# A change to a kernel

A Trainium2 kernel in Tile for eight cores. Each change is traced through the code before it is run; then its result is given, and at the end why.

## The inputs

From the reference program:

~~~python
D_MODEL = 1024
BATCH = 1
SEQ = 256
DEPTH = 1
DEC_BATCH = 1
DEC_SEQ = 256
PAST_LEN = 128
GRID_W = 64
NA_HEADS = 8
NA_HEAD_DIM = 64
NA_WIDTH = NA_HEADS * NA_HEAD_DIM
NA_ROWS = 8
NA_COLS = 16
NA_KEY_COLS = 2 * NA_COLS
SG_WIDTH = 512
SG_GROUPS = 4
SG_GROUP_DIM = SG_WIDTH // SG_GROUPS
SG_CHUNK = 128
CV_WIDTH = 512
CV_KERNEL = 31
IN_WIDTH = 3 * NA_WIDTH + 2 * SG_WIDTH + 2 * CV_WIDTH
SPLIT_POINTS = (NA_WIDTH, 2 * NA_WIDTH, 3 * NA_WIDTH, 3 * NA_WIDTH + SG_WIDTH,
                3 * NA_WIDTH + 2 * SG_WIDTH, 3 * NA_WIDTH + 2 * SG_WIDTH + CV_WIDTH)
N_BRANCH = 3
N_EXPERTS = 16
N_GROUPS = 4
EXPERTS_PER_GROUP = N_EXPERTS // N_GROUPS
TOP_K = 2
EXPERT_FF = 512
ALPHA = (2 * DEPTH) ** 0.25
BETA = (8 * DEPTH) ** -0.25
LN_EPS = 1e-5
NEG_INF = -1e30
kernel_name = "hybrid_na_sgmlp_conv_moe_encoder"
~~~

The reference program's inputs, by name, type and shape, before any split over the cores:

~~~text
x_prompt: bfloat16 [1, 256, 1024]
x_sample: bfloat16 [1, 256, 1024]
emb_ln_g: bfloat16 [1024]
emb_ln_b: bfloat16 [1024]
w_in: bfloat16 [1, 1024, 3584]
b_in: bfloat16 [1, 3584]
w_gate: bfloat16 [1, 1024, 3072]
b_gate: bfloat16 [1, 3072]
rpb: bfloat16 [1, 8, 15, 31]
w_a_o: bfloat16 [1, 512, 1024]
sg_ln_g: bfloat16 [1, 512]
sg_ln_b: bfloat16 [1, 512]
w_s: bfloat16 [1, 4, 128, 128]
b_s: bfloat16 [1, 4, 128]
w_b_o: bfloat16 [1, 512, 1024]
conv_w: bfloat16 [1, 31, 512]
conv_b: bfloat16 [1, 512]
cv_ln_g: bfloat16 [1, 512]
cv_ln_b: bfloat16 [1, 512]
w_c_o: bfloat16 [1, 512, 1024]
w_o: bfloat16 [1, 1024, 1024]
b_o: bfloat16 [1, 1024]
ln1_g: bfloat16 [1, 1024]
ln1_b: bfloat16 [1, 1024]
w_router: bfloat16 [1024, 16]
b_router: bfloat16 [16]
w_e1: bfloat16 [1, 16, 1024, 512]
w_e3: bfloat16 [1, 16, 1024, 512]
w_e2: bfloat16 [1, 16, 512, 1024]
ln2_g: bfloat16 [1, 1024]
ln2_b: bfloat16 [1, 1024]
~~~

## The kernel

This version passes the check below. Parts that the changes do not touch are left out, as marked.

~~~python
import numpy as np
import ml_dtypes
import concourse.bass as bass
import concourse.tile as tile
from concourse import mybir
from concourse.libnrt import (
    PhysicalAddress,
    get_dma_mask_from_physical,
    logical_to_physical_core_id,
)
from concourse.kernels.custom_comms.operand import DstId, remote_transfer
BF = mybir.dt.bfloat16
F32 = mybir.dt.float32
F16 = mybir.dt.float16
U32 = mybir.dt.uint32
ACT = mybir.ActivationFunctionType
ALU = mybir.AluOpType
AX = mybir.AxisListType
ENG = mybir.EngineType
ALPHA = 2.0 ** 0.25
EPS = 1e-5
NEG = -1e30
# ... lines 23 to 42 left out
def routes(arm, targets, per):
    src = arm.pa.phys
# ... lines 45 to 52 left out
    for j in order:
        free = reach[j] & ~taken
# ... lines 55 to 57 left out
        for e in mine:
            taken |= 1 << e
    return [(PhysicalAddress.from_phys(phys[j]), masks[j]) for j in range(len(targets))]
def mask_of(engines):
    return sum(1 << e for e in engines)
def kernel(tc, ins, outs):
    nc = tc.nc
    pe, dve, act, pool, sp = nc.tensor, nc.vector, nc.scalar, nc.gpsimd, nc.sync
    def w(name):
        return ins[name]
    cb = np.zeros((128, 768), np.float32)
    cb[:, 0:128] = np.eye(128)
    cb[:, 128:256] = np.arange(1, 129)[None, :]
    for tp in range(64):
        for t in range(128):
            cb[tp, 256 + t] = 1.0 if tp < t % 64 else 0.0
    cb[:, 384:512] = 1.0
    cc_, kk_ = np.meshgrid(63 - np.arange(128) % 64, np.arange(64), indexing="ij")
    start = np.clip(cc_ - 8, 0, 48)
    cb[:, 512:576] = np.where((kk_ >= start) & (kk_ < start + 16), 0.0, NEG)
    for p_ in range(128):
        cb[p_, 576 + 63 - p_ % 64] = 1.0
    const_bf = nc.inline_tensor(cb.astype(ml_dtypes.bfloat16), name="const_bf")
    cf = np.zeros((128, 216), np.float32)
    p, q = np.meshgrid(np.arange(128), np.arange(128), indexing="ij")
    cf[:, 0:128] = np.where(p % 64 == q % 64, 0.5, 0.0)
    cf[:, 128:144] = np.arange(16)[None, :]
    pairs = [(0, 1), (1, 2), (2, 3), (0, 2), (1, 3), (0, 3)]
    cf[:, 144:168] = np.arange(24)[None, :]
    cf[:, 168:192] = [4 * g + a for g in range(4) for a, _ in pairs]
    cf[:, 192:216] = [4 * g + b for g in range(4) for _, b in pairs]
    const_f = nc.inline_tensor(cf.astype(ml_dtypes.bfloat16), name="const_f")
    with (
        tc.sbuf_pool(name="sb", bufs=1) as sb,
        tc.psum_pool(name="psA", bufs=6) as psA,
        tc.psum_pool(name="psB", bufs=2) as psB,
    ):
        _n = [0]
        def t(shape, dt=BF, name=None, tag=""):
            _n[0] += 1
            return sb.tile(shape, dt, name=f"{name or 't'}_{_n[0]}", tag=tag)
        def ps(shape, dt=F32, pl=None):
            _n[0] += 1
            return (pl or psA).tile(shape, dt, name=f"ps_{_n[0]}", tag="ps")
        SR = t([128, 8, 8], F32, "SR")
# ... lines 103 to 118 left out
            sems=16,
        ) as cc:
            s_t, s_c, s_a, s_m, s_x, s_g, s_y0, s_y1, s_f0, s_f1, s_x2, s_y2, s_n, s_z, s_h0, s_h1 = cc.sems
            with tc.manual_schedule():
                CB = t([128, 768], BF, "CB")
                CFb = t([128, 216], BF, "CFb")
                CF = t([128, 216], F32, "CF")
                idf = t([128, 128], F32, "idf")
                onf = t([128, 128], F32, "onf")
                eps3 = t([128, 3], F32, "eps3")
                ident = CB[:, 0:128]
                iota1 = CB[:, 128:256]
                trid = CB[:, 256:384]
                ones = CB[:, 384:512]
                maskn = CB[:, 512:576]
                flip = CB[:, 576:640]
                identf, onesf = idf[:], onf[:]
                pairavg = CF[:, 0:128]
                eidx = CF[:, 128:144]
                pidx = CF[:, 144:168]
# ... lines 139 to 141 left out
                W = {n: t([128, 8, 128], BF, "W" + n, "W" + n) for n in ("q", "k", "v", "u", "s", "a", "g")}
                Wgt = [t([128, 8, 256], BF, f"Wgt{b}", f"Wgt{b}") for b in range(3)]
                RE = t([16, 128], BF, "RE")
                RA = t([39, 128], BF, "RA")
                RB = t([11, 128], BF, "RB")
                RC = t([16, 128], BF, "RC")
                ROWS = t([14, 512], BF, "ROWS")
                T7 = t([128, 7, 64], BF, "T7")
                xo = t([128, 512], BF, "xo")
                wsr = t([128, 128], BF, "wsr")
                Wx = {n: t([128, 4, 256], BF, "Wx" + n, "Wx" + n) for n in "cba"}
                WO = big[:].rearrange("p (k f) -> p k f", k=8)
# ... lines 154 to 158 left out
                def row(name, width=128):
                    a = w(name)
                    a = a[0] if len(a.shape) == 2 else a[:]
                    return a.rearrange("(k p) -> k p", p=width)
                def load_wo(c):
                    sp.dma_start(
                        out=WO[:, 2 * c : 2 * c + 2, :],
                        in_=w("w_o")[0, 256 * c : 256 * c + 256, :].rearrange("(k p) f -> p k f", p=128),
                    )
                names = ("emb_ln_g", "emb_ln_b", "b_o", "ln1_g", "ln1_b", "ln2_g", "ln2_b")
                col = {"q": 0, "k": 512, "v": 1024, "u": 1536, "s": 2048, "a": 2560, "g": 3072}
                def load_row(n):
                    j = names.index(n)
                    sp.dma_start(out=ROWS[2 * j : 2 * j + 2, :], in_=row(n, 512))
                for arm in tc.SwitchCoreId([ENG.SP], n=128):
# ... lines 174 to 176 left out
                    def load_w(n):
                        c0 = col[n] + 128 * i
                        sp.dma_start(
                            out=W[n][:],
                            in_=w("w_in")[0, :, c0 : c0 + 128].rearrange("(k p) f -> p k f", p=128),
                        )
                    def load_t7(h):
                        base = w("rpb")[0, h, 4:11, :]
                        sp.dma_start(
                            out=T7[64 * h : 64 * h + 64, :, :],
                            in_=bass.AP(
                                tensor=base.tensor, offset=base.offset - 48, ap=[[1, 64], [31, 7], [1, 64]]
                            ),
                        )
                    def load_bgate(br):
                        c0 = br * 1024 + 256 * i
                        sp.dma_start(
                            out=RB[2 * br : 2 * br + 2, :],
                            in_=w("b_gate")[0, c0 : c0 + 256].rearrange("(m p) -> m p", p=128),
                        )
                    def load_rb(r_, n):
                        sp.dma_start(out=RB[r_ : r_ + 1, :], in_=w(n)[0] if n == "b_s" else w(n)[:, :])
                    def load_wgt(br):
                        c0 = br * 1024 + 256 * i
                        sp.dma_start(
                            out=Wgt[br][:],
                            in_=w("w_gate")[0, :, c0 : c0 + 256].rearrange("(k p) f -> p k f", p=128),
                        )
                    def load_xo(h):
                        sp.dma_start(
                            out=xo[h * 64 : h * 64 + 64, :],
                            in_=xb[0, 64 * i : 64 * i + 64, h * 512 : h * 512 + 512],
                        )
# ... lines 210 to 242 left out
                    load_wgt(2)
                    load_row("emb_ln_g")
                    load_row("emb_ln_b")
                def load_e(tiles, name, e):
                    sp.dma_start(out=tiles[e][:], in_=w(name)[0, e].rearrange("(k p) f -> p k f", p=128))
                def hold(dst, src):
                    pool.tensor_copy(dst, src)
                mhalf = t([128, 4], F32, "mhalf")
                hp = t([128, 286], F16, "hp")
                wz = t([128, 128], BF, "wz")
                dve.memset(wz[:], 0.0)
                pool.memset(mhalf[:], -0.5)
                none8 = t([128, 8], F32, "none8")
                pool.memset(none8[:], -1.0)
                pool.memset(hp[:], 0.0)
                mkb = t([128, 9, 2], BF, "mkb")
                pool.memset(mkb[:], 0.0)
                pool.memset(onf[:], 1.0)
                pool.memset(eps3[:], 0.0)
                pool.memset(eps3[:, 1:2], EPS)
                def rstd_of(var_ap, n):
                    ve = t([128, n], F32, "ve")
                    dve.tensor_scalar(ve[:], var_ap, EPS, None, op0=ALU.add)
                    r = t([128, n], F32, "rstd")
                    pool.tensor_tensor(r[:], ve[:], mhalf[:, 0:n], op=ALU.pow)
                    return r
                def pick(lo, n, rows):
                    return ident[0:rows, lo : lo + 1].broadcast_to([rows, n])
                def warm(n, wide=False):
                    pw = ps([128, 512])
                    for _ in range(n):
                        if wide:
                            pe.matmul(pw[:], lhsT=wz[:], rhs=CB[:, 0:512], start=True, stop=True)
                        else:
                            pe.matmul(pw[:, 0:128], lhsT=wz[:], rhs=wz[:], start=True, stop=True)
                def proj(n):
                    o = ps([128, 256])
                    for j, k in enumerate((0, 1, 5, 2, 6, 3, 7, 4)):
                        pe.matmul(o[:], lhsT=W[n][:, k, :], rhs=xT[:, k, :], start=(j == 0), stop=(j == 7))
                    return o
                def proj_tok(n, r_):
                    o = ps([128, 2, 128])
                    for T in range(2):
                        pe.matmul(o[:, T, :], lhsT=pick(r_, 128, 39), rhs=RA[:], start=True, stop=False)
                        for k in range(8):
                            pe.matmul(
                                o[:, T, :], lhsT=xT[:, k, T * 128 : T * 128 + 128], rhs=W[n][:, k, :],
                                start=False, stop=(k == 7),
                            )
                    return o
                def send_quad(src, dst, sem):
                    for arm in tc.SwitchCoreId([ENG.Pool], n=128):
                        me = arm.logical % 8
                        q0 = me // 4 * 4
                        cc.remote_dma_fused(
                            [
                                remote_transfer(
                                    dst_ids=[DstId(rid=pa.rid, pnc=pa.pnc)],
                                    dma_engine_mask=mask_of(en),
                                    remote_sem=sem.sem,
                                    src=src(j),
                                    dst=dst[:, me % 4, :],
                                )
                                for j, (pa, en) in enumerate(routes(arm, [q0 + j for j in range(4)], 4))
                            ]
                        )
                    cc.wait_inc(sem, 16, acquire=[dst[:]])
                def hs_a(sts):
                    m3 = t([128, 3], F32)
                    dve.bn_aggr(m3[:, 0:2], sts)
                    dve.scalar_tensor_tensor(
                        m3[:, 1:2], m3[:, 0:1], m3[:, 0:1], m3[:, 1:2], op0=ALU.mult, op1=ALU.add
                    )
                    dve.tensor_scalar(m3[:, 2:3], m3[:, 0:1], -1.0, None, op0=ALU.mult)
                    return m3
                def hs_b(m3):
                    pm = ps([128, 3], F32, psB)
                    pe.matmul(pm[:], lhsT=pairavg, rhs=m3[:], start=True, stop=True)
                    mm = t([128, 3], F32)
                    dve.tensor_tensor(mm[:], pm[:], eps3[:], op=ALU.add)
                    return mm
                def hs_c(mm):
                    ve = t([128, 1], F32)
                    dve.scalar_tensor_tensor(
                        ve[:], mm[:, 0:1], mm[:, 2:3], mm[:, 1:2], op0=ALU.mult, op1=ALU.add
                    )
                    r = t([128, 1], F32)
                    pool.tensor_tensor(r[:], ve[:], mhalf[:, 0:1], op=ALU.pow)
                    return r
                hv = {}
                def spread(n, scale=1.0):
                    j = names.index(n)
                    ph = ps([128, 512], F32, psB)
                    for h in range(2):
                        pe.matmul(
                            ph[64 * h : 64 * h + 64, :], lhsT=pick(2 * j + h, 64, 14), rhs=ROWS[:],
                            start=True, stop=True,
                        )
                    hv[n] = t([128, 512], F32, n, f"hv{j % 5}")
                    act.activation(hv[n][:], ph[:], ACT.Copy, scale=scale)
                warm(48)
                ident16 = t([128, 128], F16, "ident16")
                xT = t([128, 8, 256], F16, "xT", "xT")
                xh = [t([128, 1024], F16, f"xh{T}", f"xh{T}") for T in range(2)]
                act.copy(ident16[:], ident)
                pce = ps([128, 16], BF, psB)
                pe.transpose(pce[:], RE[:], ident[0:16, 0:16])
                emb = t([128, 16], F32, "emb")
                act.copy(emb[:], pce[:])
                embg, embb = emb[:, 0:8], emb[:, 8:16]
                st0 = [t([128, 2, 6], F32) for _ in range(2)]
                mv0 = [t([128, 2], F32) for _ in range(2)]
                def x_stats(T, h):
                    dve.bn_stats(st0[T][:, h, :], xin[T][:, h * 512 : h * 512 + 512])
                def x_rstd(T):
                    dve.bn_aggr(mv0[T][:], st0[T][:])
                    return rstd_of(mv0[T][:, 1:2], 1)
                def x_norm(T, r):
                    dve.tensor_scalar(
                        xh[T][:], xin[T][:], mv0[T][:, 0:1], r[:], op0=ALU.subtract, op1=ALU.mult
                    )
# ... lines 364 to 366 left out
                def x_transpose(T):
                    ts = slice(T * 128, T * 128 + 128)
                    for k in (4, 5, 6, 7, 0, 1, 2, 3) if T == 0 else (0, 1, 2, 3, 5, 6, 7, 4):
                        if k < 4:
                            dst = tpA[:, k, ts]
                        elif T == 0:
                            dst = tpB[0][:, k - 4, :]
                        else:
                            dst = tpD[:] if k == 4 else tpB[1][:, k - 5, :]
                        pe.transpose(dst, xh[T][:, k * 128 : k * 128 + 128], ident16[:])
                def x_drain_act(T):
                    for k in range(4 + T, 8):
                        act.activation(
                            xT[:, k, T * 128 : T * 128 + 128], tpB[T][:, k - 4 - T, :], ACT.Identity,
                            bias=embb[:, k : k + 1], scale=embg[:, k : k + 1],
                        )
                def x_drain_dve():
                    for k in range(5):
                        dve.tensor_scalar(
                            xT[:, k, :] if k < 4 else xT[:, k, 128:256], tpA[:, k, :] if k < 4 else tpD[:],
                            embg[:, k : k + 1], embb[:, k : k + 1], op0=ALU.mult, op1=ALU.add,
                        )
# ... lines 389 to 398 left out
                PA = t([128, 39], F32, "PA")
# ... lines 400 to 413 left out
                NP = 19
# ... lines 415 to 447 left out
                ST = t([128, 4, 2], F32, "ST")
                def own_stats(j, src):
                    st = t([128, 6], F32)
                    dve.bn_stats(st[:], src)
                    return lambda: dve.bn_aggr(ST[:, j, :], st[:])
# ... lines 453 to 500 left out
                def load_x(m):
                    sp.dma_start(out=Wx[m][:], in_=w(f"w_{m}_o")[0].rearrange("(s p) f -> p s f", p=128))
# ... lines 503 to 511 left out
                for T in range(2):
                    act.copy(cvr[:, T], pc[T][:])
                tg = t([128, 3, 2, 256], F16, "tg")
                def gate_mm(br, m):
                    pz = ps([128, 256])
                    for k in range(8):
                        pe.matmul(
                            pz[:], lhsT=Wgt[br][:, k, m * 128 : m * 128 + 128], rhs=xT[:, k, :],
                            start=(k == 0), stop=(k == 7),
                        )
                    j = br * 2 + m
                    return lambda: act.activation(
                        tg[:, br, m, :], pz[:], ACT.Tanh, bias=PH[:, j : j + 1], scale=0.5
                    )
                g20 = gate_mm(2, 0)
                pcb = ps([128, 11], BF, psB)
                pe.transpose(pcb[:], RB[:], ident[0:11, 0:11])
                PB = t([128, 11], F32, "PB")
                act.copy(PB[:], pcb[:])
                sgbp = ps([128, 128], F32, psB)
                pe.matmul(sgbp[:], lhsT=pick(9, 128, 11), rhs=RB[:], start=True, stop=True)
                sgbB = t([128, 128], BF, "sgbB")
                act.copy(sgbB[:], sgbp[:])
                st = t([128, 6], F32)
                act.copy(CF[:], CFb[:])
                dve.bn_stats(st[:], xo[:])
                m3x = hs_a(st[:])
                kT = t([128, 256], F16, "kT")
                dve.tensor_scalar(kT[:], pk[:], bcf[:, 1:2], None, op0=ALU.add)
                scs = {}
                def scores(T):
                    both = [(slice(h * 64, h * 64 + 64), ps([128, 256])) for h in range(2)]
                    for rr in range(2):
                        r0 = 3 - 2 * T - rr
                        for hs, s_ in both:
                            pe.matmul(
                                s_[64 * rr : 64 * rr + 64, :], lhsT=flip[hs, :],
                                rhs=T7[hs, r0 : r0 + 4, :].rearrange("p r c -> p (r c)"),
                                start=True, stop=False,
                            )
                    for h, (hs, s_) in enumerate(both):
                        pe.matmul(
                            s_[:], lhsT=qT[hs, T * 128 : T * 128 + 128], rhs=kT[hs, :],
                            start=False, stop=True,
                        )
                        scs[T, h] = s_
                P_ = {}
                rsum = t([128, 4], F32, "rsum")
                def soft(T, h):
                    s_ = scs[T, h]
                    nm = t([128, 1], F32)
                    dve.tensor_reduce(nm[:], s_[:], axis=AX.X, op=ALU.max, negate=True)
                    Pe = t([128, 256], F16)
                    j = TH.index((T, h))
                    act.activation(
                        Pe[:], s_[:], ACT.Exp, bias=nm[:], scale=1.0, accum_out=rsum[:, j : j + 1]
                    )
                    P_[T, h] = Pe
                TH = [(0, 0), (0, 1), (1, 0), (1, 1)]
                for T in range(2):
                    scores(T)
                PH = t([128, 8], F32, "PH")
# ... lines 574 to 593 left out
                RR = t([128, 128], F32, "RR")
# ... lines 595 to 644 left out
                def normalise(h):
                    dve.reciprocal(rinv[:, 2 * h : 2 * h + 2], rsum[:, 2 * h : 2 * h + 2])
                    for j in (2 * h, 2 * h + 1):
                        Pb[TH[j]] = t([128, 256], F16)
                        dve.tensor_scalar(Pb[TH[j]][:], P_[TH[j]][:], rinv[:, j : j + 1], None, op0=ALU.mult)
# ... lines 650 to 657 left out
                for T in range(2):
# ... lines 659 to 664 left out
                    PT = t([128, 2, 2, 128], F16)
# ... lines 666 to 694 left out
                for br, F, n in ((2, 0, "c"), (1, 256, "b"), (0, None, "a")):
                    for m in range(2):
                        pb = ps([128, 256])
                        for s in range(4):
                            pe.matmul(
                                pb[:], lhsT=Wx[n][:, s, m * 128 : m * 128 + 128],
                                rhs=Fa[:, s, :] if F is None else Fcs[:, s, F : F + 256],
                                start=(s == 0), stop=(s == 3),
                            )
# ... lines 704 to 707 left out
                        elif br == 1:
                            pool.tensor_tensor(acc[m][:], o[:], acc[m][:], op=ALU.add)
                        else:
                            prod[m] = o
                for m in range(2):
# ... lines 713 to 716 left out
                        op=ALU.add,
                    )
                send_quad(lambda j: mg[:, j, :], mgr, s_m)
                hold(E1w[0][0:1, 0, 0:1], mg[0:1, 0, 0:1])
                load_e(E1w, "w_e1", 0)
                hold(E3w[0][0:1, 0, 0:1], mg[0:1, 0, 0:1])
                load_e(E3w, "w_e3", 0)
                for n in names[0:3]:
                    spread(n, 1.0 if n == "b_o" else ALPHA)
                mo_mm = hs_b(m3x)
                ro = hs_c(mo_mm)
                bb = t([128, 512], F32, "bb", "bb")
                xg_ = t([128, 512], F32, "xg_", "xg_")
                dve.scalar_tensor_tensor(
                    xg_[:], xo[:], mo_mm[:, 0:1], hv["emb_ln_g"][:], op0=ALU.subtract, op1=ALU.mult
                )
                dve.tensor_tensor(bb[:], hv["emb_ln_b"][:], hv["b_o"][:], op=ALU.add)
                xnA = t([128, 512], F32, "xn", "xn")
                dve.scalar_tensor_tensor(xnA[:], xg_[:], ro[:], bb[:], op0=ALU.mult, op1=ALU.add)
                pcc = ps([128, 16], BF, psB)
                pe.transpose(pcc[:], RC[:], ident[0:16, 0:16])
                PC = t([128, 16], F32, "PC")
                act.copy(PC[:], pcc[:])
                wrg = t([128, 8, 16], F32, "wrg")
                wrb = t([128, 8, 16], F32, "wrb")
                pool.tensor_tensor(
                    wrg[:], wr[:], PC[:, 0:8].unsqueeze(2).broadcast_to([128, 8, 16]), op=ALU.mult
                )
                pool.tensor_tensor(
                    wrb[:], wr[:], PC[:, 8:16].unsqueeze(2).broadcast_to([128, 8, 16]), op=ALU.mult
                )
                wsum = t([128, 2, 16], F32, "wsum")
                for j, wt in enumerate((wrg, wrb)):
                    dve.tensor_reduce(wsum[:, j, :], wt[:].rearrange("p k e -> p e k"), axis=AX.X, op=ALU.add)
                warm(13)
                y1 = t([128, 512], F32, "y1", "Wq")
                st1 = t([128, 2, 6], F32, "st1")
                y1T = t([128, 4, 128], F32, "y1T", "Wv")
                for n in range(2):
                    ns = slice(n * 256, n * 256 + 256)
                    py = ps([128, 256])
                    for k in range(8):
                        for h in range(2):
                            pe.matmul(
                                py[64 * h : 64 * h + 64, :], lhsT=mgr[:, k // 2, k % 2 * 64 : k % 2 * 64 + 64],
                                rhs=WO[:, k, h * 512 + n * 256 : h * 512 + n * 256 + 256],
                                start=(k == 0), stop=(k == 7),
                            )
                    dve.scalar_tensor_tensor(y1[:, ns], py[:], 0.5, xnA[:, ns], op0=ALU.mult, op1=ALU.add)
                    dve.bn_stats(st1[:, n, :], y1[:, ns])
                m3 = hs_a(st1[:])
                for n in range(2):
                    ptr = ps([128, 2, 128])
                    for c in range(2):
                        pe.transpose(ptr[:, c, :], y1[:, (2 * n + c) * 128 : (2 * n + c) * 128 + 128], identf)
                    act.copy(y1T[:, 2 * n : 2 * n + 2, :], ptr[:])
                    if n == 0:
                        pcs = ps([128, 32], F32, psB)
                        pe.matmul(pcs[:], lhsT=onesf, rhs=wsum[:].rearrange("p a b -> p (a b)"), start=True, stop=True)
                        c10 = t([128, 2, 16], F32, "c10")
                        act.copy(c10[:].rearrange("p a b -> p (a b)"), pcs[:])
                pl = psB.tile([128, 16], F32, name="plog", tag="ps")
                def logits(n):
                    for c in (2 * n, 2 * n + 1):
                        for h in range(2):
                            for d in range(2):
                                pe.matmul(
                                    pl[64 * d : 64 * d + 64, :], lhsT=y1T[:, c, h * 64 : h * 64 + 64],
                                    rhs=wrg[:, h * 4 + c, :],
                                    start=(c == 0 and h == 0), stop=(c == 3 and h == 1),
                                )
                logits(0)
                warm(4)
                mm1 = hs_b(m3)
                m1 = mm1[:, 0:1]
                r1 = hs_c(mm1)
                def send_x(n):
                    yc = t([128, 256], F16, f"yc{n}")
                    dve.tensor_scalar(
                        yc[:], y1[:, n * 256 : n * 256 + 256], m1, r1[:], op0=ALU.subtract, op1=ALU.mult
                    )
                    sem = (s_x, s_x2)[n]
                    inc = cc.remote_dma_broadcast_einops(xa[n][:], yc[:], remote_sem=sem, repeat="R p f -> S p R f")
                    cc.wait_inc(sem, inc, acquire=[xa[n][:]])
                logits(1)
                warm(4, True)
                lt = t([128, 16], F32, "lt")
                dve.scalar_tensor_tensor(lt[:], c10[:, 0, :], m1, pl[:], op0=ALU.mult, op1=ALU.subtract)
                nl = t([128, 16], F32, "nl")
                dve.scalar_tensor_tensor(nl[:], lt[:], r1[:], c10[:, 1, :], op0=ALU.mult, op1=ALU.subtract)
                ex = t([128, 16], F32, "ex")
                act.activation(ex[:], nl[:], ACT.Exp)
                send_x(0)
                sg = t([128, 16], F32, "sg")
                for n in names[3:5]:
                    spread(n, ALPHA)
                    warm(6 if n == names[4] else 4, True)
                dve.tensor_scalar(sg[:], ex[:], 1.0, None, op0=ALU.add)
                dve.reciprocal(sg[:], sg[:])
                sbt = t([128, 4, 4], F32, "sbt")
                dve.tensor_tensor(sbt[:].rearrange("p a b -> p (a b)"), sg[:], brt[:], op=ALU.add)
# ... lines 818 to 936 left out
                for e in range(2):
# ... lines 938 to 951 left out
                    dve.scalar_tensor_tensor(sl[:], th[:], 1.0, p1[:], op0=ALU.add, op1=ALU.mult)
                    hT = t([128, 4, 128], BF, "hT", f"hT{e}")
                    dve.tensor_tensor(hT[:], sl[:], p3[:], op=ALU.mult)
                    hTs.append(hT)
                    if e == 0:
                        z1 = t([128, 512], F32, "z1", "Wk")
                        dve.scalar_tensor_tensor(z1[:], y1[:], m1, hv["ln1_g"][:], op0=ALU.subtract, op1=ALU.mult)
                        x1 = t([128, 512], F32, "x1", "Wu")
                        dve.scalar_tensor_tensor(x1[:], z1[:], r1[:], hv["ln1_b"][:], op0=ALU.mult, op1=ALU.add)
                pieces = ((0, 256), (256, 128), (384, 128))
                def second(n, e):
                    lo, wd = pieces[n]
                    pY = ps([128, 2, wd])
                    for m in range(4):
                        pe.matmul(
                            pY[:], lhsT=hTs[e][:, m, :],
                            rhs=E2w[e][:, m, :].rearrange("p (h f) -> p h f", h=2)[:, :, lo : lo + wd],
                            start=(m == 0), stop=(m == 3),
                        )
                    if e == 0:
                        dve.tensor_copy(Yt[:, e, :, lo : lo + wd], pY[:])
                    else:
                        act.copy(Yt[:, e, :, lo : lo + wd], pY[:])
                def combine(n):
                    lo, wd = pieces[n]
                    yp = t([128, 8, wd], BF, f"yp{n}", ("Wgt0", "Wxc", "Wxb")[n])
                    q = 512 // wd
                    for j, S in enumerate(range(0, 8, q)):
                        pm = ps([128, q, wd])
                        for s in range(q):
                            for e in range(2):
                                for h in range(2):
                                    pe.matmul(
                                        pm[64 * h : 64 * h + 64, s, :],
                                        lhsT=PTm[:, e, (S + s) * 64 : (S + s) * 64 + 64],
                                        rhs=Yt[:, e, h, lo : lo + wd], start=(e == 0), stop=(e == 1),
                                    )
                        if j % 2 == 0:
                            dve.tensor_copy(yp[:, S : S + q, :], pm[:])
                        else:
                            act.copy(yp[:, S : S + q, :], pm[:])
                    sem = (s_y0, s_y1, s_y2)[n]
                    inc = cc.remote_dma_broadcast_einops(
                        yr[n], yp[:], remote_sem=sem, rearrange="R p S f -> S p R f"
                    )
                    cc.wait_inc(sem, inc, acquire=[yr[n]])
                y2 = t([128, 512], F32, "y2", "Ws")
                sts = t([128, 3, 6], F32, "sts")
                def collect(n):
                    lo, wd = pieces[n]
                    cs = slice(lo, lo + wd)
                    py2 = ps([128, wd])
                    for R in range(8):
                        pe.matmul(py2[:], lhsT=ident, rhs=yr[n][:, R, :], start=(R == 0), stop=(R == 7))
                    dve.scalar_tensor_tensor(
                        y2[:, cs], py2[:], 1.0, x1[:, cs], op0=ALU.mult, op1=ALU.add
                    )
                    dve.bn_stats(sts[:, n, :], y2[:, cs])
                second(0, 0)
                second(0, 1)
                second(1, 0)
                second(2, 0)
                combine(0)
                second(1, 1)
                second(2, 1)
                combine(1)
                combine(2)
                warm(8)
                for n in range(3):
                    collect(n)
                def norm2(y, stats, tz, to):
                    m3 = hs_a(stats)
                    warm(6)
                    mm = hs_b(m3)
                    r = hs_c(mm)
                    z = t([128, 512], F32, "z2", tz)
                    dve.scalar_tensor_tensor(
                        z[:], y[:], mm[:, 0:1], hv["ln2_g"][:], op0=ALU.subtract, op1=ALU.mult
                    )
                    ob = t([128, 512], BF, "ob", to)
                    dve.scalar_tensor_tensor(ob[:], z[:], r[:], hv["ln2_b"][:], op0=ALU.mult, op1=ALU.add)
                    return ob
                def send_out(ob, dst, sems):
                    for arm in tc.SwitchCoreId([ENG.Pool], n=128):
                        me = arm.logical % 8
                        if me == 0:
                            for h, sem in enumerate(sems):
                                cc.wait_inc(sem, 56, acquire=[dst[64 * h : 64 * h + 64]])
                            continue
                        ((pa, en),) = routes(arm, [0], 8)
                        for h, sem in enumerate(sems):
                            hs = slice(64 * h, 64 * h + 64)
                            cc.remote_dma_fused(
                                [
                                    remote_transfer(
                                        dst_ids=[DstId(rid=pa.rid, pnc=pa.pnc)],
                                        dma_engine_mask=mask_of(en),
                                        remote_sem=sem.sem,
                                        src=ob[hs, :],
                                        dst=dst[hs, me, :],
                                    )
                                ]
                            )
                def store_out(ob, src, eng, kind):
                    for arm in tc.SwitchCoreId([kind], n=128):
                        if arm.logical % 8 == 0:
                            for h in range(2):
                                eng.dma_start(
                                    out=outs[0][0, 0:64, h * 512 : h * 512 + 512], in_=ob[h * 64 : h * 64 + 64, :]
                                )
                            for h in range(2):
                                for b in range(2):
                                    r0 = 1 - b
                                    eng.dma_start(
                                        out=outs[b][0, 64 * r0 : 256, h * 512 : h * 512 + 512].rearrange(
                                            "(r p) f -> p r f", p=64
                                        ),
                                        in_=src[h * 64 : h * 64 + 64, 4 * b + r0 : 4 * b + 4, :],
                                    )
                ob = norm2(y2, sts[:], "Wa", "ob")
                send_out(ob, fin, (s_f0, s_f1))
                store_out(ob, fin, sp, ENG.SP)
                cni = t([128, 1], mybir.dt.int32, "cni")
                dve.tensor_reduce(cni[:], cn[:].rearrange("p r e -> p (r e)"), axis=AX.X, op=ALU.max)
                cti = t([128, 2], mybir.dt.int32, "cti")
                dve.tensor_copy(cti[:], cnt[:])
                most = nc.values_load(
                    cni[0:1, 0:1], engines=[ENG.PE, ENG.DVE, ENG.Activation, ENG.Pool], min_val=0, max_val=512
                )
# ... lines 1081 to 1083 left out
                def more(e, j):
# ... lines 1085 to 1141 left out
                    for S in range(8):
                        pm = ps([128, 512])
                        for h in range(2):
                            pe.matmul(
                                pm[64 * h : 64 * h + 64, :], lhsT=PTj[:, S * 64 : S * 64 + 64], rhs=Yj[:, h, :],
                                start=True, stop=True,
                            )
                        dve.tensor_tensor(ypx[:, S, :], pm[:], ypx[:, S, :], op=ALU.add)
                with tc.If(most > 128):
                    dve.memset(yrt[:], 0.0)
# ... lines 1152 to 1158 left out
                                more(e, 2)
                                with tc.If(ct > 384):
                                    more(e, 3)
                    inc = cc.remote_dma_broadcast_einops(yx, ypx, remote_sem=s_z, rearrange="R p S f -> S p R f")
                    cc.wait_inc(s_z, inc, acquire=[yx])
                    px = ps([128, 512])
                    for R in range(8):
                        pe.matmul(px[:], lhsT=ident, rhs=yx[:, R, :], start=(R == 0), stop=(R == 7))
                    y2x = t([128, 512], F32, "y2x", "Wu")
                    dve.tensor_tensor(y2x[:], px[:], y2[:], op=ALU.add)
                    stx = t([128, 6], F32, "stx")
                    dve.bn_stats(stx[:], y2x[:])
                    obx = norm2(y2x, stx[:], "Wk", "Wv")
                    send_out(obx, fin2, (s_h0, s_h1))
                    store_out(obx, fin2, pool, ENG.Pool)
~~~

## The check

Each version is built for the chip and then run in the instruction-level simulator with its race detector on. The run must end, and the outputs must be finite and agree with the reference within bounds. A version can fail by a data race, a semaphore race, a deadlock, NaN or inf, wrong values, a read of memory that it has not written, or a refusal by the build. The simulator fills memory that was never written with NaN and refuses most reads of bytes that still belong to an earlier tile. Tile gives a tile its slot at its first write; tiles of one tag take their slots in the order in which the code first writes them, while other ready work may be reordered; a deadlock over slots is found when the kernel is built. The race detector takes semaphore waits and drains, with what follows from them, as order. Queue order serves between TensorE's matmuls and transposes, except in the row-tile case below; on another engine it does not order a compute instruction's write after an earlier compute instruction's read, whatever the distance. It also counts as data races, when nothing orders them, two engines on one PSUM bank and 32-partition quadrant, reads included; two matmuls from different row tiles of one tiling mode into one bank and quadrant; and two Pool instructions in which different Q7 cores both read or both write the same 16 partitions, the cores being counted from each operand's start partition. A wait on an engine's compute instruction covers its earlier compute instructions. Most reads of SBUF or PSUM bytes last written under another tensor's name are refused, padding included.

## Change 1, to the kernel above

~~~diff
--- before.py
+++ after.py
@@ -80,7 +80,7 @@
     const_bf = nc.inline_tensor(cb.astype(ml_dtypes.bfloat16), name="const_bf")
     cf = np.zeros((128, 216), np.float32)
     p, q = np.meshgrid(np.arange(128), np.arange(128), indexing="ij")
-    cf[:, 0:128] = np.where(p % 64 == q % 64, 0.5, 0.0)
+    cf[:, 0:128] = np.where(p % 64 == q % 64, 2.0**-10, 0.0)
     cf[:, 128:144] = np.arange(16)[None, :]
     pairs = [(0, 1), (1, 2), (2, 3), (0, 2), (1, 3), (0, 3)]
     cf[:, 144:168] = np.arange(24)[None, :]
@@ -125,7 +125,6 @@
                 CF = t([128, 216], F32, "CF")
                 idf = t([128, 128], F32, "idf")
                 onf = t([128, 128], F32, "onf")
-                eps3 = t([128, 3], F32, "eps3")
                 ident = CB[:, 0:128]
                 iota1 = CB[:, 128:256]
                 trid = CB[:, 256:384]
@@ -258,8 +257,6 @@
                 mkb = t([128, 9, 2], BF, "mkb")
                 pool.memset(mkb[:], 0.0)
                 pool.memset(onf[:], 1.0)
-                pool.memset(eps3[:], 0.0)
-                pool.memset(eps3[:, 1:2], EPS)
                 def rstd_of(var_ap, n):
                     ve = t([128, n], F32, "ve")
                     dve.tensor_scalar(ve[:], var_ap, EPS, None, op0=ALU.add)
@@ -307,28 +304,28 @@
                             ]
                         )
                     cc.wait_inc(sem, 16, acquire=[dst[:]])
-                def hs_a(sts):
-                    m3 = t([128, 3], F32)
-                    dve.bn_aggr(m3[:, 0:2], sts)
-                    dve.scalar_tensor_tensor(
-                        m3[:, 1:2], m3[:, 0:1], m3[:, 0:1], m3[:, 1:2], op0=ALU.mult, op1=ALU.add
-                    )
-                    dve.tensor_scalar(m3[:, 2:3], m3[:, 0:1], -1.0, None, op0=ALU.mult)
-                    return m3
-                def hs_b(m3):
-                    pm = ps([128, 3], F32, psB)
-                    pe.matmul(pm[:], lhsT=pairavg, rhs=m3[:], start=True, stop=True)
-                    mm = t([128, 3], F32)
-                    dve.tensor_tensor(mm[:], pm[:], eps3[:], op=ALU.add)
-                    return mm
-                def hs_c(mm):
+                def token_mean(sums):
+                    n = sums.shape[-1]
+                    pm = ps([128, n], F32, psB)
+                    pe.matmul(pm[:], lhsT=pairavg, rhs=sums, start=True, stop=True)
+                    m = t([128, 1], F32)
+                    dve.tensor_reduce(m[:], pm[:], axis=AX.X, op=ALU.add)
+                    m2 = t([128, 1], F32)
+                    dve.tensor_tensor(m2[:], m[:], m[:], op=ALU.mult)
+                    e = t([128, 1], F32)
+                    dve.tensor_scalar(e[:], m2[:], -1.0, EPS, op0=ALU.mult, op1=ALU.add)
+                    return m, e
+                def mean_sq(pq, sq, j, n):
+                    pe.matmul(pq[:], lhsT=pairavg, rhs=sq, start=(j == 0), stop=(j == n - 1))
+                def rstd_pool(pq, e):
                     ve = t([128, 1], F32)
-                    dve.scalar_tensor_tensor(
-                        ve[:], mm[:, 0:1], mm[:, 2:3], mm[:, 1:2], op0=ALU.mult, op1=ALU.add
-                    )
+                    dve.tensor_scalar(ve[:], pq[:], e[:], None, op0=ALU.add)
                     r = t([128, 1], F32)
                     pool.tensor_tensor(r[:], ve[:], mhalf[:, 0:1], op=ALU.pow)
                     return r
+                def sum_sq(src, dst):
+                    junk = t([128, 512], BF, "junk", "xg_")
+                    act.activation(junk[:, 0 : src.shape[-1]], src, ACT.Square, accum_out=dst)
                 hv = {}
                 def spread(n, scale=1.0):
                     j = names.index(n)
@@ -535,7 +532,12 @@
                 st = t([128, 6], F32)
                 act.copy(CF[:], CFb[:])
                 dve.bn_stats(st[:], xo[:])
-                m3x = hs_a(st[:])
+                mvx = t([128, 2], F32, "mvx")
+                dve.bn_aggr(mvx[:], st[:])
+                dve.scalar_tensor_tensor(
+                    mvx[:, 1:2], mvx[:, 0:1], mvx[:, 0:1], mvx[:, 1:2], op0=ALU.mult, op1=ALU.add
+                )
+                dve.tensor_scalar(mvx[:], mvx[:], 512.0, None, op0=ALU.mult)
                 kT = t([128, 256], F16, "kT")
                 dve.tensor_scalar(kT[:], pk[:], bcf[:, 1:2], None, op0=ALU.add)
                 scs = {}
@@ -723,12 +725,14 @@
                 load_e(E3w, "w_e3", 0)
                 for n in names[0:3]:
                     spread(n, 1.0 if n == "b_o" else ALPHA)
-                mo_mm = hs_b(m3x)
-                ro = hs_c(mo_mm)
+                mo, eo = token_mean(mvx[:, 0:1])
+                pqo = ps([128, 1], F32, psB)
+                mean_sq(pqo, mvx[:, 1:2], 0, 1)
+                ro = rstd_pool(pqo, eo)
                 bb = t([128, 512], F32, "bb", "bb")
                 xg_ = t([128, 512], F32, "xg_", "xg_")
                 dve.scalar_tensor_tensor(
-                    xg_[:], xo[:], mo_mm[:, 0:1], hv["emb_ln_g"][:], op0=ALU.subtract, op1=ALU.mult
+                    xg_[:], xo[:], mo[:], hv["emb_ln_g"][:], op0=ALU.subtract, op1=ALU.mult
                 )
                 dve.tensor_tensor(bb[:], hv["emb_ln_b"][:], hv["b_o"][:], op=ALU.add)
                 xnA = t([128, 512], F32, "xn", "xn")
@@ -750,7 +754,8 @@
                     dve.tensor_reduce(wsum[:, j, :], wt[:].rearrange("p k e -> p e k"), axis=AX.X, op=ALU.add)
                 warm(13)
                 y1 = t([128, 512], F32, "y1", "Wq")
-                st1 = t([128, 2, 6], F32, "st1")
+                st1 = t([128, 2, 2], F32, "st1")
+                pq1 = psA.tile([128, 1], F32, name="pq1", tag="ps")
                 y1T = t([128, 4, 128], F32, "y1T", "Wv")
                 for n in range(2):
                     ns = slice(n * 256, n * 256 + 256)
@@ -762,34 +767,39 @@
                                 rhs=WO[:, k, h * 512 + n * 256 : h * 512 + n * 256 + 256],
                                 start=(k == 0), stop=(k == 7),
                             )
-                    dve.scalar_tensor_tensor(y1[:, ns], py[:], 0.5, xnA[:, ns], op0=ALU.mult, op1=ALU.add)
-                    dve.bn_stats(st1[:, n, :], y1[:, ns])
-                m3 = hs_a(st1[:])
+                    dve.scalar_tensor_tensor(
+                        y1[:, ns], py[:], 0.5, xnA[:, ns], op0=ALU.mult, op1=ALU.add, accum_out=st1[:, 0, n : n + 1]
+                    )
+                    if n == 0:
+                        sum_sq(y1[:, ns], st1[:, 1, n : n + 1])
+                pl = psA.tile([128, 16], F32, name="plog", tag="ps")
+                def logits(n):
+                    for c in (2 * n, 2 * n + 1):
+                        for h in range(2):
+                            pe.matmul(
+                                pl[:], lhsT=y1T[:, c, h * 64 : h * 64 + 64].unsqueeze(1).broadcast_to([128, 2, 64]),
+                                rhs=wrg[:, h * 4 + c, :],
+                                start=(c == 0 and h == 0), stop=(c == 3 and h == 1),
+                            )
                 for n in range(2):
                     ptr = ps([128, 2, 128])
                     for c in range(2):
                         pe.transpose(ptr[:, c, :], y1[:, (2 * n + c) * 128 : (2 * n + c) * 128 + 128], identf)
-                    act.copy(y1T[:, 2 * n : 2 * n + 2, :], ptr[:])
                     if n == 0:
+                        act.copy(y1T[:, 0:2, :], ptr[:])
+                        sum_sq(y1[:, 256:512], st1[:, 1, 1:2])
                         pcs = ps([128, 32], F32, psB)
                         pe.matmul(pcs[:], lhsT=onesf, rhs=wsum[:].rearrange("p a b -> p (a b)"), start=True, stop=True)
                         c10 = t([128, 2, 16], F32, "c10")
                         act.copy(c10[:].rearrange("p a b -> p (a b)"), pcs[:])
-                pl = psB.tile([128, 16], F32, name="plog", tag="ps")
-                def logits(n):
-                    for c in (2 * n, 2 * n + 1):
-                        for h in range(2):
-                            for d in range(2):
-                                pe.matmul(
-                                    pl[64 * d : 64 * d + 64, :], lhsT=y1T[:, c, h * 64 : h * 64 + 64],
-                                    rhs=wrg[:, h * 4 + c, :],
-                                    start=(c == 0 and h == 0), stop=(c == 3 and h == 1),
-                                )
+                        mean_sq(pq1, st1[:, 1, 0:1], 0, 2)
+                        m1t, e1 = token_mean(st1[:, 0, :])
+                    else:
+                        dve.tensor_copy(y1T[:, 2:4, :], ptr[:])
+                m1 = m1t[:]
+                mean_sq(pq1, st1[:, 1, 1:2], 1, 2)
+                r1 = rstd_pool(pq1, e1)
                 logits(0)
-                warm(4)
-                mm1 = hs_b(m3)
-                m1 = mm1[:, 0:1]
-                r1 = hs_c(mm1)
                 def send_x(n):
                     yc = t([128, 256], F16, f"yc{n}")
                     dve.tensor_scalar(
@@ -958,6 +968,8 @@
                         dve.scalar_tensor_tensor(z1[:], y1[:], m1, hv["ln1_g"][:], op0=ALU.subtract, op1=ALU.mult)
                         x1 = t([128, 512], F32, "x1", "Wu")
                         dve.scalar_tensor_tensor(x1[:], z1[:], r1[:], hv["ln1_b"][:], op0=ALU.mult, op1=ALU.add)
+                dum2 = t([128, 1], F32, "dum2")
+                act.activation(dum2[:], onf[:, 0:1], ACT.Sqrt)
                 pieces = ((0, 256), (256, 128), (384, 128))
                 def second(n, e):
                     lo, wd = pieces[n]
@@ -996,7 +1008,8 @@
                     )
                     cc.wait_inc(sem, inc, acquire=[yr[n]])
                 y2 = t([128, 512], F32, "y2", "Ws")
-                sts = t([128, 3, 6], F32, "sts")
+                sts = t([128, 2, 3], F32, "sts")
+                pq2 = psB.tile([128, 1], F32, name="pq2", tag="ps")
                 def collect(n):
                     lo, wd = pieces[n]
                     cs = slice(lo, lo + wd)
@@ -1004,9 +1017,9 @@
                     for R in range(8):
                         pe.matmul(py2[:], lhsT=ident, rhs=yr[n][:, R, :], start=(R == 0), stop=(R == 7))
                     dve.scalar_tensor_tensor(
-                        y2[:, cs], py2[:], 1.0, x1[:, cs], op0=ALU.mult, op1=ALU.add
-                    )
-                    dve.bn_stats(sts[:, n, :], y2[:, cs])
+                        y2[:, cs], py2[:], 1.0, x1[:, cs], op0=ALU.mult, op1=ALU.add, accum_out=sts[:, 0, n : n + 1]
+                    )
+                    sum_sq(y2[:, cs], sts[:, 1, n : n + 1])
                 second(0, 0)
                 second(0, 1)
                 second(1, 0)
@@ -1017,20 +1030,25 @@
                 combine(1)
                 combine(2)
                 warm(8)
+                def norm2(y, pq, m, e, tz, to):
+                    z = t([128, 512], F32, "z2", tz)
+                    ob = t([128, 512], BF, "ob", to)
+                    sd = t([128, 1], F32)
+                    act.activation(sd[:], pq[:], ACT.Sqrt, bias=e[:])
+                    dve.scalar_tensor_tensor(
+                        z[:], y[:], m[:], hv["ln2_g"][:], op0=ALU.subtract, op1=ALU.mult
+                    )
+                    rs = t([128, 1], F32)
+                    dve.reciprocal(rs[:], sd[:])
+                    dve.scalar_tensor_tensor(ob[:], z[:], rs[:], hv["ln2_b"][:], op0=ALU.mult, op1=ALU.add)
+                    return ob
                 for n in range(3):
                     collect(n)
-                def norm2(y, stats, tz, to):
-                    m3 = hs_a(stats)
-                    warm(6)
-                    mm = hs_b(m3)
-                    r = hs_c(mm)
-                    z = t([128, 512], F32, "z2", tz)
-                    dve.scalar_tensor_tensor(
-                        z[:], y[:], mm[:, 0:1], hv["ln2_g"][:], op0=ALU.subtract, op1=ALU.mult
-                    )
-                    ob = t([128, 512], BF, "ob", to)
-                    dve.scalar_tensor_tensor(ob[:], z[:], r[:], hv["ln2_b"][:], op0=ALU.mult, op1=ALU.add)
-                    return ob
+                for n in range(2):
+                    mean_sq(pq2, sts[:, 1, n : n + 1], n, 3)
+                m2, e2 = token_mean(sts[:, 0, :])
+                mean_sq(pq2, sts[:, 1, 2:3], 2, 3)
+                ob = norm2(y2, pq2, m2, e2, "Wa", "ob")
                 def send_out(ob, dst, sems):
                     for arm in tc.SwitchCoreId([ENG.Pool], n=128):
                         me = arm.logical % 8
@@ -1068,7 +1086,6 @@
                                         ),
                                         in_=src[h * 64 : h * 64 + 64, 4 * b + r0 : 4 * b + 4, :],
                                     )
-                ob = norm2(y2, sts[:], "Wa", "ob")
                 send_out(ob, fin, (s_f0, s_f1))
                 store_out(ob, fin, sp, ENG.SP)
                 cni = t([128, 1], mybir.dt.int32, "cni")
@@ -1165,9 +1182,14 @@
                     for R in range(8):
                         pe.matmul(px[:], lhsT=ident, rhs=yx[:, R, :], start=(R == 0), stop=(R == 7))
                     y2x = t([128, 512], F32, "y2x", "Wu")
-                    dve.tensor_tensor(y2x[:], px[:], y2[:], op=ALU.add)
-                    stx = t([128, 6], F32, "stx")
-                    dve.bn_stats(stx[:], y2x[:])
-                    obx = norm2(y2x, stx[:], "Wk", "Wv")
+                    stx = t([128, 2], F32, "stx")
+                    dve.scalar_tensor_tensor(
+                        y2x[:], px[:], 1.0, y2[:], op0=ALU.mult, op1=ALU.add, accum_out=stx[:, 0:1]
+                    )
+                    sum_sq(y2x[:], stx[:, 1:2])
+                    m2x, e2x = token_mean(stx[:, 0:1])
+                    pqx = ps([128, 1], F32, psB)
+                    mean_sq(pqx, stx[:, 1:2], 0, 1)
+                    obx = norm2(y2x, pqx, m2x, e2x, "Wk", "Wv")
                     send_out(obx, fin2, (s_h0, s_h1))
                     store_out(obx, fin2, pool, ENG.Pool)
~~~

### Trace

1. Hunks in order.
 - `cf[:, 0:128]`: the pair matrix goes from 0.5 to 2**-10.
 - `eps3` and its two Pool memsets go.
 - `hs_a/hs_b/hs_c` become `token_mean`, `mean_sq`, `rstd_pool`, `sum_sq`; the last writes `junk` under tag `xg_`.
 - `m3x` becomes `mvx` [128,2], scaled by 512.
 - `mo`, `eo`, `pqo` (psB) and `ro` replace `mo_mm`.
 - `st1` becomes [128,2,2]; `pq1` and `pl` come from psA; the y1 writes gain `accum_out`.
 - `logits` uses one 128-wide stationary operand; the `warm(4)` line and the `hs_b` and `hs_c` lines beside it go.
 - `dum2` is a Sqrt on `onf`.
 - `sts` becomes [128,2,3], `pq2` comes from psB, and `collect` sums.
 - `norm2` uses ACT Sqrt and `dve.reciprocal`; its call moves up.
 - The overflow `If` uses `stx` [128,2] and `pqx`.

2. Scaling. A token has 1024 features, 512 on partition p and 512 on p±64. `p % 64 == q % 64` gives two ones per column, so the product is (s_p + s_{p+64})/1024, the mean. 2**-10 is a power of two, exact in bf16 and in the copy into `CF`. For xo, `bn_aggr` gives mean and variance of 512; var + m² is E[x²]; times 512 makes both sums. The old 0.5 averaged two half means, so the two agree. `token_mean` on `st1[:, 0, :]` multiplies two columns and `tensor_reduce` adds them. For `sts` there are three columns, of 256, 128 and 128 features. The scale holds for all four callers.

3. Variance. `e` = EPS − m², and `pq` = E[y²], so `ve` = var + EPS. Pool raises that to −0.5, and `norm2` takes sqrt then reciprocal. Does cancellation hurt? The sums are fp32 and the data are residual sums that are then normalised, so a mean far above the spread is not expected. `junk` is bf16, but the Trainium skill's page on activation tables says the accumulator output adds the fp32 results, so that rounding does not enter the sums. The Sqrt argument stays positive under the same consideration.

4. `accum_out` on `scalar_tensor_tensor`: in0 is PSUM, in1 SBUF, one PSUM tensor input only. Trip n=0 writes `st1[:, 0, 0:1]`, n=1 writes `st1[:, 0, 1:2]`; ACT writes `st1[:, 1, 0:1]` and `[1, 1:2]`. The four words are distinct and all written before the reads `st1[:, 0, :]`, `st1[:, 1, 0:1]`, `st1[:, 1, 1:2]`. The accumulator and its destination are F32. That the sum is of the stored value is taken as given. No unwritten word remains.

5. `junk` under `xg_`. The last read of `xg_` is DVE's write of `xnA`, before the first `sum_sq`. At bufs=1 each `junk` waits for the previous holder's release. Nobody reads `junk`, so no foreign bytes are read; only 256, 128 or 512 columns are written. Could a later holder wait for something behind it? Each earlier holder ends with one ACT instruction on the same queue, and `xg_` ends on DVE, whose inputs do not depend on these sums. The slot always comes free. 512 bf16 fits inside the 2048 bytes of `xg_`.

6. psB has two slots. xo part: the spreads are drained by ACT; `pm` is written and read by the DVE reduce, then `pqo` takes a slot and is read into `ve`; then `pcc`. The y1 part: `pcs`, drained into `c10`, then `pm`. At most two are live, and none needs a third to progress. Late part: `pq2` is created before `collect`, but its first write is `mean_sq(pq2, ..., 0, 3)` after all three collects; `pm` takes the other slot; the third `mean_sq` needs no slot. Then `sd` reads `pq2`. In the `If`, `pm` precedes `pqx`. No slot cycle.

7. psA has six slots. First writes run: `py` twice, `ptr`0, `pq1`, `ptr`1, `pl`, then the `pw` of `warm(4, True)`. `py` is released by DVE's y1 write and its slots return; `ptr`0 by ACT, `ptr`1 by DVE. `pq1` ends at `ve`, `pl` at `lt`. Six slots suffice.

8. Engine order as a cycle. PE: transposes 0, `pcs`, `mean_sq` 0, the `token_mean` matmul, transposes 1, `mean_sq` 1, logits. ACT: square 0, copy y1T 0, square 1, copy `c10`. DVE: y1 writes, reduce, m², e, copy y1T 1, `ve`. PE's `mean_sq` 0 waits on ACT's square 0, which waits on y1 n=0 only. DVE's reduce waits on PE's mean matmul, whose inputs are earlier DVE accumulators. DVE's copy waits on transposes 1, later on PE but with no wait on that copy. The graph runs forward.

9. Accumulation in `pq1` stays open while `pm`, `ptr`1 are written. Each PSUM tile is padded to a bank, so another group's `start` cannot clear its bits; the PSUM page of the Trainium skill puts a zero region at one bank by written quadrants. `start` is j==0, stop j==1; for `pq2` j=0,1 then 2 of 3. Is the bank read before the last matmul? `rstd_pool` and `sd` follow it in the code and depend on it.

10. `logits`: `y1T[:, c, h*64:h*64+64].unsqueeze(1).broadcast_to([128, 2, 64])` is a 128-column stationary operand with a step-0 middle dim, partition dim 0 unchanged. The output [128,16] has token t in rows t and 64+t, as the d loop gave. Eight matmuls, start on (0,0), stop on (3,1). `logits(0)` reads the ACT half, `logits(1)` the DVE half. A three-dim lhsT is new; the SBUF page of the Trainium skill treats later dims as element steps within the partition, and fp32 takes no fast weight load. Builder behaviour is not printed; nothing shown refuses it.

11. `norm2`. `act.activation(sd[:], pq[:], ACT.Sqrt, bias=e[:])` reads PSUM on ACT, legal, with an SBUF [128,1] bias. z and ob keep tags `Wa`/`ob` and `Wk`/`Wv`; earlier holders `z1` and `y1T` have no later reader in the printed code. `dum2` reads `onf`, memset to 1.0. In the `If`, Activation is among the engines of `most`. DVE reciprocal feeds `rs`, read as a scalar: Tile puts the wait in, including same engine.

12. Removed names: `eps3`, `hs_*`, `m3`, `mm1`, `mo_mm` have no use in the printed remainder; `m1` and `r1[:]` survive for `send_x`, `lt`, `nl`, `z1`, `x1`. `m1 = m1t[:]` keeps its form. SBUF growth is a few [128,1] tiles against removed stats tiles, small.

13. Weighing: no step left a fault open. The riskiest access is the step-0 three-dim stationary operand in `logits`, which the unchanged partition dim and matching [128,16] output close; next is `junk` under `xg_`, closed by `xnA` being the last reader. The forecast is that the version passes.

Verdict before the run: it passes the check (chance of passing: 80 in 100).

### Result

The version was refused by the build.

~~~text
AssertionError: matmul: the stationary operand (lhsT) lowers to [[512, 128], [0, 2], [1, 64]], which must be a [K, M] pattern with exactly one free dimension (got 3 dims including the partition dim); slice or rearrange lhsT so its free dims merge (the compiler back end: "RHS AP can only have one free dimension")
~~~

## Trying a fix

Step 10 met this operand and let it through. The message's [0, 2] and [1, 64] are the `broadcast_to([128, 2, 64])` dims of `y1T` behind 128 partitions of row 512. A stationary operand may have one free dimension, and steps 0 and 1 cannot merge. The repair needs one 64-column run per matmul.

~~~diff
--- before.py
+++ after.py
@@ -777,9 +777,10 @@
                     for c in (2 * n, 2 * n + 1):
                         for h in range(2):
-                            pe.matmul(
-                                pl[:], lhsT=y1T[:, c, h * 64 : h * 64 + 64].unsqueeze(1).broadcast_to([128, 2, 64]),
-                                rhs=wrg[:, h * 4 + c, :],
-                                start=(c == 0 and h == 0), stop=(c == 3 and h == 1),
-                            )
+                            for d in range(2):
+                                pe.matmul(
+                                    pl[64 * d : 64 * d + 64, :], lhsT=y1T[:, c, h * 64 : h * 64 + 64],
+                                    rhs=wrg[:, h * 4 + c, :],
+                                    start=(c == 0 and h == 0), stop=(c == 3 and h == 1),
+                                )
                 for n in range(2):
                     ptr = ps([128, 2, 128])
~~~

Each stationary operand becomes [512, 128], [1, 64], the form the passing kernel used. The two `d` halves write different quadrants of `pl`, so neither `start` clears the other's bits, and rows t and 64 + t still hold token t. `pl` keeps its psA slot. The build stopped here, so other parts remain untested in the simulator: `accum_out` on `scalar_tensor_tensor`, `junk` under `xg_`, the open `pq1` group and the Sqrt form. Their slots and orders recount cleanly. Chance of passing: 79 in 100.

The patched version passed the check.

The run confirms that the patched version builds and passes the check; it was not run on a chip. The patch cures the fault by removing the refused operand, adds no order, and gives up one part of the change: `logits` again issues sixteen matmuls instead of eight. `pl` stays in psA. The run tested the other hunks only together. The printed lines show no second operand of this form to mend. One 64-column run per matmul is one repair, not the only one: a tile that stores the 64 columns twice side by side would also give a single free dimension. That form was not tried.

## Why change 1 failed

The deciding rule is the build's own: the free dims of a stationary operand have to reduce to a single one. Two of them with nonzero steps merge where the outer step equals the inner run's length times its step, here 64 elements, and the broadcast's outer step is 0. Before the change, the `d` loop protected these lines: each matmul took one contiguous run of `y1T`, and the duplication was made in the output rows of `pl`.

On a chip. The build refuses this version, so no program exists and nothing reaches a chip.

The trace in hindsight. Step 10 reached the right line and closed it wrongly. It noted "A three-dim lhsT is new" and ended with "Builder behaviour is not printed; nothing shown refuses it", an absence taken for permission. How later dims are addressed within a partition, for which it cited the SBUF page, is a different question from how many of them a stationary operand may have.

The printed kernel gave a warning. Its broadcast stationary operands come from `pick`, `ident[0:rows, lo : lo + 1].broadcast_to([rows, n])`, a single free dim of step 0, and slices such as `W[n][:, k, :]` and `PTj[:, S * 64 : S * 64 + 64]` have one too. The 64-column duplicate was the first printed one that could not merge. That suggests the rule without stating it.

Step 13 ranked this operand as the riskiest, then called it closed by the partition dim and the output shape, neither of which bears on the number of free dims. The patched version changes these matmuls alone, the operand and the rows of `pl` that each one writes, and passes.

To carry over. When a change slices, rearranges or broadcasts `lhsT` in a new way, write out its lowered [step, count] list: after the partition dim, one free dim must remain once dims that can merge are merged, and a step of 0 outside a longer contiguous run does not merge.
